# A change to a kernel

A Trainium2 kernel in Tile. Each change is traced through the code before it is run; then its result is given, and at the end why.

## The inputs

From the reference program:

~~~python
D_MODEL = 1024
BATCH = 1
SEQ = 1024
DEPTH = 2
A_WIDTH = D_MODEL // 4
A_GROUPS = 4
A_KERNEL = 31
B_HEADS = 4
B_HEAD_DIM = D_MODEL // 16
B_WIDTH = B_HEADS * 2 * B_HEAD_DIM
C_WIDTH = D_MODEL // 4
C_HEADS = 4
C_HEAD_DIM = C_WIDTH // C_HEADS
CHUNK = 128
MIX_WIDTH = A_WIDTH + B_WIDTH + C_WIDTH
IN_WIDTH = 2 * A_WIDTH + 3 * B_WIDTH + 2 * C_WIDTH
FFN_DIM = ((8 * D_MODEL // 3 + 127) // 128) * 128
FFN_KERNEL = 3
ROPE_THETA = 10000.0
ATTN_BLOCK = 128
LN_EPS = 1e-5
DEEPNORM_ALPHA = (2 * DEPTH) ** 0.25
DEEPNORM_BETA = (8 * DEPTH) ** -0.25
kernel_name = "hybrid_conv_diffattn_gmlp_deepnorm"
_first_inputs = setup_inputs
_narrow_inputs = setup_inputs
~~~

The reference program's inputs, by name, type and shape:

~~~text
x: float32 [1, 1024, 1024]
c: float32 [1, 1024]
positions: int32 [1, 1024]
w_ada: float32 [2, 1024, 6144]
b_ada: float32 [2, 6144]
w_in: float32 [2, 1024, 2560]
b_in: float32 [2, 2560]
conv_a_w: float32 [2, 31, 256]
conv_a_b: float32 [2, 256]
gn_a_g: float32 [2, 256]
gn_a_b: float32 [2, 256]
lam_p: float32 [2, 4, 64]
subln_g: float32 [2, 128]
ln_c_g: float32 [2, 256]
ln_c_b: float32 [2, 256]
w_sp: float32 [2, 4, 128, 128]
b_sp: float32 [2, 4, 128]
w_out: float32 [2, 1024, 1024]
b_out: float32 [2, 1024]
w_up: float32 [2, 1024, 5632]
b_up: float32 [2, 5632]
conv_f_w: float32 [2, 3, 5632]
conv_f_b: float32 [2, 5632]
w_down: float32 [2, 2816, 1024]
b_down: float32 [2, 1024]
ln_g: float32 [2, 2, 1024]
ln_b: float32 [2, 2, 1024]
~~~

## The kernel

This version passes the check below. Parts that the changes do not touch are left out, as marked.

~~~python
import math
from collections import deque
from itertools import chain
from contextlib import ExitStack, nullcontext
import numpy as np
import concourse.bass as bass
import concourse.tile as tile
from concourse import mybir
from concourse.masks import make_identity
F32 = mybir.dt.float32
F32R = mybir.dt.float32r
BF16 = mybir.dt.bfloat16
I32 = mybir.dt.int32
AF = mybir.ActivationFunctionType
ALU = mybir.AluOpType
AX = mybir.AxisListType
P = 128
D = 1024
S = 1024
L = 2
KT = D // P
NT = S // P
FF = 2816
NF = FF // P
EPS = 1e-5
ALPHA = (2 * L) ** 0.25
NEG = -1.0e30
KA = (0, 1, 6, 7)
PC = {}
def _pc(name, n, off=[0]):
    PC[name] = off[0]
    off[0] += n
# ... lines 33 to 36 left out
NPC = PC["bdn"] + 8
ZT = {"a": 0, "g": 2, "q": 4, "k": 8}
class Trunk:
    def __init__(self, ctx, tc, a):
        self.tc, self.nc, self.a = tc, tc.nc, a
        self.bufs = {"Xa": 2, "Xb": 2, "Xc": 4, "Ya": 8, "Yb": 4, "Yc": 4, "Ra": 4, "Rb": 4, "tmp": 4, "raw": 3, "rows": 3}
        self.pages = ctx.enter_context(tc.tile_pool(name="pages", bufs=1))
        self.const = ctx.enter_context(tc.tile_pool(name="const", bufs=1))
        self.small = ctx.enter_context(tc.tile_pool(name="small", bufs=2))
        self.ps_ctx = None
        self.mark = None
        self.dram = ctx.enter_context(tc.tile_pool(name="dram", bufs=1, space=bass.MemoryType.DRAM))
        self.uid = 0
        self.bg = deque()
        self.bg_off = 250
    def nm(self, s):
        self.uid += 1
        return f"{s}_{self.uid}"
    def page(self, tag, nm, dt=F32, shape=(P, 1024)):
        return self.pages.tile(list(shape), dt, tag=tag, name=self.nm(nm), bufs=self.bufs[tag])
    def psum(self, mm, bank, fill=0):
        if self.ps_ctx:
            self.ps_ctx.close()
        self.ps_ctx = ExitStack()
        self.ps = self.ps_ctx.enter_context(
            self.tc.tile_pool(name=self.nm("ps"), bufs=1, space=bass.MemoryType.PSUM, reuse_waits="tile"))
        self.psb = {"mm": mm, "bank": bank, "fill": fill}
    def mm(self, nm):
        return self.ps.tile([P, 1024], F32, tag="mm", name=self.nm(nm), bufs=self.psb["mm"])
    def bank(self, nm, tag="bank"):
        tag = tag if self.psb[tag] else "bank"
        return self.ps.tile([P, 512], F32, tag=tag, name=self.nm(nm), bufs=self.psb[tag])
    def sm(self, nm, shape, dt=F32, bufs=2):
        return self.small.tile(list(shape), dt, tag=nm, name=self.nm(nm), bufs=bufs)
    def cst(self, nm, shape, dt=F32):
        return self.const.tile(list(shape), dt, tag=nm, name=nm, bufs=1)
    def pump(self, n):
        with self.tc.high_priority(offset=-self.bg_off):
            while n > 0 and self.bg:
                try:
                    self.step(self.bg[0])
                    n -= 1
                except StopIteration:
                    self.bg.popleft()
    def step(self, gen):
        if self.mark is None:
            next(gen)
        else:
            with self.tc.issue_after(self.mark.ins):
                next(gen)
    def mix(self, a, b):
        live = [a, b]
        while live:
            for g in list(live):
                try:
                    with self.tc.high_priority(offset=-600 if g is b else 0):
                        next(g)
                    yield
                except StopIteration:
                    live.remove(g)
    def drain_bg(self):
        self.pump(1 << 30)
    def split(self, hi, lo, src, lo_eng=None):
        nc = self.nc
        nc.scalar.copy(hi, src)
        (lo_eng or nc.gpsimd).tensor_tensor(out=lo, in0=src, in1=hi.bitcast(F32), op=ALU.subtract)
    def mm3(self, ps, lh, ll, rh, rl, first, last):
        mm = self.nc.tensor.matmul
        mm(ps, lh, rh, start=first, stop=False)
        mm(ps, lh, rl, start=False, stop=False)
        mm(ps, ll, rh, start=False, stop=last)
    def rsqrt(self, var, out):
        nc = self.nc
        n = var.shape[-1]
        nc.vector.tensor_scalar(out=out, in0=var, scalar1=EPS, scalar2=None, op0=ALU.add)
        nc.gpsimd.tensor_tensor(out=out, in0=out, in1=self.mhalf[:, :n], op=ALU.pow)
    def rsqrt_vec(self, var, y, t):
        v = self.nc.vector
        v.tensor_scalar(out=var, in0=var, scalar1=EPS, scalar2=None, op0=ALU.add)
        yi = y.bitcast(I32)
        v.tensor_scalar(out=yi, in0=var.bitcast(I32), scalar1=1, scalar2=None, op0=ALU.logical_shift_right)
        v.tensor_scalar(out=yi, in0=yi, scalar1=-1, scalar2=0x5F3759DF, op0=ALU.mult, op1=ALU.add)
        for _ in range(3):
            v.tensor_tensor(out=t, in0=y, in1=y, op=ALU.mult)
            v.tensor_tensor(out=t, in0=t, in1=var, op=ALU.mult)
            v.tensor_scalar(out=t, in0=t, scalar1=-0.5, scalar2=1.5, op0=ALU.mult, op1=ALU.add)
            v.tensor_tensor(out=y, in0=y, in1=t, op=ALU.mult)
    def col(self, l, nm, i=0, n=1):
        o = PC[nm] + i
        return self.pc[l][:, o:o + n]
    def setup(self):
# ... lines 128 to 132 left out
        self.maskb = self.cst("maskb", [P, P], BF16)
        nc.gpsimd.memset(self.maskb, 0.0)
        nc.gpsimd.affine_select(out=self.maskb, in_=self.maskb, pattern=[[-1, P]], compare_op=ALU.is_ge, fill=NEG,
                                base=0, channel_multiplier=1)
        self.ones = self.cst("ones", [P, 1])
# ... lines 138 to 152 left out
        d = lambda nm, sh, dt=F32: self.dram.tile(list(sh), dt, name=nm, tag=nm, bufs=1)
        self.d_trig = d("d_trig", [2, P, S])
        self.d_q = [d(f"d_q{l}", [4, P, 2, S]) for l in range(L)]
        self.d_k = [d(f"d_k{l}", [4, P, 2, S]) for l in range(L)]
        self.d_v = [d(f"d_v{l}", [4, P, NT, P]) for l in range(L)]
        self.d_yb = [d(f"d_yb{l}", [2, P, S]) for l in range(L)]
        self.d_xb = d("d_xb", [NT, P, D])
        self.d_act = [d(f"d_act{l}", [NF, P, S]) for l in range(L)]
        self.d_r = [d(f"d_r{l}", [NT, P, D]) for l in range(L)]
        self.d_gab = d("d_gab", [L, 2, 2 * KT, P])
    def lam_cols(self):
# ... lines 164 to 173 left out
        for l in range(L):
            init = 0.8 - 0.6 * math.exp(-0.3 * l)
            nl = self.cst(f"nlam{l}", [P, 1])
            nc.vector.tensor_tensor(out=nl, in0=e[:, l, 1:2], in1=e[:, l, 0:1], op=ALU.subtract)
            nc.vector.tensor_scalar(out=nl, in0=nl, scalar1=-init, scalar2=None, op0=ALU.add)
            self.nlam.append(nl)
# ... lines 180 to 216 left out
    def mod_acc(self, l, idx):
        nc = self.nc
        tag, atag = self.mod_cfg
        acc = self.mod_tile[-1] if tag is None else self.page(atag, "macc")
        for k in range(KT):
            raw = self.mod_tile[k % (len(self.mod_tile) - 1)] if tag is None else self.page(tag, "wada")
            nc.sync.dma_start(raw, self.a["w_ada"][l, k * P:(k + 1) * P, idx * D:(idx + 1) * D])
            ck = self.cact[:, k:k + 1]
# ... lines 225 to 230 left out
    def mod_col(self, l, idx, out):
        nc = self.nc
        acc = yield from self.mod_acc(l, idx)
        pb = self.bank("modp", "fill" if self.mod_cfg[0] else "bank")
        for k in range(KT):
            nc.tensor.matmul(pb[:, k:k + 1], acc[:, k * P:(k + 1) * P], self.ones, start=True, stop=True)
        nc.vector.tensor_tensor(out=out, in0=pb[:, 0:KT], in1=self.col(l, "bada", idx * 8, 8), op=ALU.add)
        yield
    def mod_row(self, l, idx, g):
# ... lines 240 to 246 left out
        else:
            pl, pw = (l, 0) if g == 1 else (l - 1, 1)
            nc.vector.scalar_tensor_tensor(out=ga[:, 1], in0=self.col(pl, "lnb", pw * 8, 8), scalar=ALPHA, in1=ga[:, 1],
                                           op0=ALU.mult, op1=ALU.add)
        pt = self.bank("gatet", "fill")
        nc.tensor.transpose(pt[0:2 * KT, 0:P], ga.rearrange("p a k -> p (a k)"), self.ident)
        gr = self.page(self.mod_cfg[1], "gater", shape=(2 * KT, P)) if self.mod_cfg[1] else self.mod_tile[-1][:2 * KT, :P]
# ... lines 254 to 256 left out
    def affine_cols(self, l, w):
        nc = self.nc
        sc, sh = self.modc[l, w, "sc"], self.modc[l, w, "sh"]
        nc.vector.tensor_scalar(out=sc, in0=sc, scalar1=1.0, scalar2=None, op0=ALU.add)
        if l or w:
            pl, pw = (l, 0) if w == 1 else (l - 1, 1)
            g, b = self.col(pl, "lng", pw * 8, 8), self.col(pl, "lnb", pw * 8, 8)
            t = self.sm("afft", [P, 8])
            nc.vector.tensor_tensor(out=t, in0=b, in1=sc, op=ALU.mult)
            nc.vector.tensor_tensor(out=sh, in0=sh, in1=t, op=ALU.add)
            nc.vector.tensor_tensor(out=sc, in0=sc, in1=g, op=ALU.mult)
# ... lines 268 to 277 left out
                yield from self.mod_col(l, idx, self.modc[l, w, "sc"])
            else:
                yield from self.mod_row(l, idx, w)
    def alloc_h(self, X):
        flat = []
        for tag, n in ((X + "a", 4), (X + "a", 4), (X + "b", 2), (X + "b", 2), (X + "c", 1), (X + "c", 1), (X + "c", 1),
                       (X + "c", 1)):
            g = self.page(tag, "h", F32R, (P, n, 1024))
            flat += [g[:, i] for i in range(n)]
        return flat[:KT], flat[KT:]
    def to_h(self, rows, H, half, sc, sh, w):
        nc = self.nc
        hi, lo = H
        sl = slice(half * 512, (half + 1) * 512)
        for k in range(KT):
            pb = self.bank("tr")
            for j in range(4):
                nc.tensor.transpose(pb[:, j * P:(j + 1) * P], rows[half * 4 + j][:, k * P:(k + 1) * P], self.ident)
            self.evac_h(pb, H, k, sl, sc, sh, "dp" if w == 0 and k % 2 else "ad")
    def evac_h(self, pb, H, k, sl, sc, sh, mode):
        nc = self.nc
        hi, lo = H
        hf = self.page("tmp", "hf", shape=(P, 512))
        self.evac_mark = nc.scalar.activation(out=hf, in_=pb, func=AF.Identity, scale=sc[:, k:k + 1], bias=sh[:, k:k + 1])
        eng = {"a": nc.scalar, "d": nc.vector, "p": nc.gpsimd}
        if mode[0] == "a":
            self.evac_mark = nc.scalar.copy(hi[k][:, sl], hf)
        else:
            nc.vector.tensor_copy(hi[k][:, sl], hf)
        eng[mode[1]].tensor_tensor(out=lo[k][:, sl], in0=hf, in1=hi[k][:, sl].bitcast(F32), op=ALU.subtract)
    def ln_rows(self, r, act=False):
        nc = self.nc
        st = self.sm("lnst", [P, 2, 6], bufs=3)
        for h in range(2):
            nc.vector.bn_stats(out=st[:, h], in_=r[:, h * 512:(h + 1) * 512])
        mv = self.sm("lnmv", [P, 2], bufs=3)
        nc.vector.bn_aggr(out=mv, in_=st)
        rs = self.sm("lnrs", [P, 1], bufs=3)
        self.rsqrt(mv[:, 1:2], rs)
        if act:
            nm = self.sm("lnnm", [P, 1], bufs=3)
            self.mark = nc.vector.scalar_tensor_tensor(out=nm, in0=mv[:, 0:1], scalar=-1.0, in1=rs, op0=ALU.mult,
                                                       op1=ALU.mult)
            nc.scalar.activation(out=r, in_=r, func=AF.Identity, scale=rs, bias=nm)
        else:
            self.mark = nc.vector.tensor_scalar(out=r, in0=r, scalar1=mv[:, 0:1], scalar2=rs, op0=ALU.subtract,
                                                op1=ALU.mult)
    def load_win(self, l, m, tag, lo_eng=None):
        nc = self.nc
        raw = self.page("raw", "win")
        nc.sync.dma_start(raw, self.a["w_fm"][l, m])
        hi, lo = self.page(tag, "wh", F32R), self.page(tag, "wl", F32R)
        self.split(hi, lo, raw, lo_eng)
        return hi, lo
    def proj(self, l, m, H, tag, lo_eng=None):
        return self.proj_mm(self.load_win(l, m, tag, lo_eng), H)
    def rotate(self, rot, ps, bias, scale):
        for b in range(4):
            src = slice((b ^ 1) * 32, (b ^ 1) * 32 + 32)
            self.nc.scalar.activation(out=rot[b * 32:b * 32 + 32], in_=ps[src], func=AF.Identity, bias=bias[src],
                                      scale=scale)
    def proj_fill(self, l, m, H, tag, z, bias, scale, rot):
        hi, lo = self.load_win(l, m, tag)
        for half in range(2):
            sl = slice(half * 512, (half + 1) * 512)
            pb = self.bank("prf", "fill")
            for k in range(KT):
                ks = slice(k * P, (k + 1) * P)
                self.mm3(pb, hi[:, ks], lo[:, ks], H[0][k][:, sl], H[1][k][:, sl], k == 0, k == KT - 1)
            self.nc.scalar.activation(out=z[:, sl], in_=pb, func=AF.Identity, bias=bias, scale=scale)
            self.rotate(rot[:, sl], pb, bias, scale)
    def proj_mm(self, w, H):
        hi, lo = w
        ps = self.mm("prj")
        for half in range(2):
            sl = slice(half * 512, (half + 1) * 512)
            for k in range(KT):
                ks = slice(k * P, (k + 1) * P)
                self.mm3(ps[:, sl], hi[:, ks], lo[:, ks], H[0][k][:, sl], H[1][k][:, sl], k == 0, k == KT - 1)
        return ps
    def conv_taps(self, l, y, acc, c):
        nc = self.nc
        w = lambda j: self.col(l, "caw", c * 31 + j)
        nc.vector.tensor_scalar(out=acc, in0=y, scalar1=w(30), scalar2=self.col(l, "cab", c), op0=ALU.mult, op1=ALU.add)
        yield
        for d in range(1, 31):
            nc.vector.scalar_tensor_tensor(out=acc[:, d:], in0=y[:, :S - d], scalar=w(30 - d), in1=acc[:, d:],
                                           op0=ALU.mult, op1=ALU.add)
            yield
    def group_norm(self, l, acc, O):
        nc = self.nc
        yt = []
        for q in range(2):
# ... lines 371 to 373 left out
            for j in range(4):
                t = q * 4 + j
                pb = self.bank("gnp")
                for c in range(2):
                    nc.tensor.transpose(pb[:, c * P:(c + 1) * P], acc[c][:, t * P:(t + 1) * P], self.ident)
# ... lines 379 to 387 left out
            nc.vector.tensor_scalar(out=mean, in0=mean, scalar1=0.5, scalar2=None, op0=ALU.mult)
            nc.vector.tensor_tensor(out=dm, in0=st[:, :, 1], in1=st[:, :, 4], op=ALU.subtract)
            nc.vector.tensor_tensor(out=dm, in0=dm, in1=dm, op=ALU.mult)
            nc.vector.tensor_tensor(out=var, in0=st[:, :, 2], in1=st[:, :, 5], op=ALU.add)
# ... lines 392 to 396 left out
            v = y.rearrange("p t (g e) -> p (t g) e", e=64)
            nc.vector.tensor_tensor(out=v, in0=v, in1=mean.unsqueeze(2).to_broadcast([P, 16, 64]), op=ALU.subtract)
            nc.vector.tensor_tensor(out=v, in0=v, in1=var.unsqueeze(2).to_broadcast([P, 16, 64]), op=ALU.mult)
            yield
        self.ya = []
        for c in range(2):
            ya = self.page(O + "c", "ya")
            for q in range(2):
                pb = self.bank("gnt")
                for j in range(4):
                    nc.tensor.transpose(pb[:, j * P:(j + 1) * P], yt[q][:, j, c * P:(c + 1) * P], self.ident)
# ... lines 408 to 431 left out
    def bias_row(self, l, o, n):
        row = self.page("rows", "brow", shape=(P, n))
        self.nc.sync.dma_start(row, self.a["prow"][l, o:o + n].partition_broadcast(P))
        return row
    def stage_v(self, l, H, O):
        nc = self.nc
        brow = self.bias_row(l, 0, 512)
        def evac(tp, ps):
            vf = self.page("Ra", "vf", shape=(P, 2, 4, P))
            nc.vector.tensor_tensor(out=vf.rearrange("p t h e -> p t (h e)"), in0=ps.rearrange("p (t e) -> p t e", t=2),
                                    in1=brow.unsqueeze(1).to_broadcast([P, 2, 512]), op=ALU.add)
            for tt in range(2):
                nc.sync.dma_start(self.d_v[l][:, :, tp * 2 + tt, :].rearrange("h p e -> p h e"), vf[:, tt])
            self.pump(14)
        self.proj_tm(l, 0, H, O, evac)
    def qk_head(self, l, h, H, O, pump, ws=(0, 1), fill=False):
        nc = self.nc
        if h == 0:
# ... lines 450 to 455 left out
        for w in ws:
# ... lines 457 to 470 left out
            nc.scalar.copy(rot.bitcast(F32R), z)
            nc.vector.tensor_tensor(out=z, in0=z, in1=rot, op=ALU.subtract)
            for x, t in enumerate((rot, z)):
                nc.sync.dma_start((self.d_q, self.d_k)[w][l][h, :, x, :], t)
            self.pump(pump)
    def spatial_weights(self, l):
        nc = self.nc
        wf = self.page("tmp", "wsp", shape=(P, 4, P))
        nc.sync.dma_start(wf, self.a["w_sp"][l].rearrange("h t s -> t h s"))
        pb = self.bank("wspT")
        for h in range(4):
            nc.tensor.transpose(pb[:, h * P:(h + 1) * P], wf[:, h], self.ident)
        wt = self.page("tmp", "wspt", shape=(P, 4, P))
        nc.scalar.copy(wt.rearrange("p h t -> p (h t)"), pb)
        nc.gpsimd.affine_select(out=wt, in_=wt, pattern=[[0, 4], [1, P]], compare_op=ALU.is_ge, fill=0.0, base=0,
                                channel_multiplier=-1)
        whl = self.page("rows", "wsphl", F32R, (P, 2, 512))
        self.split(whl[:, 0], whl[:, 1], wt.rearrange("p h t -> p (h t)"), nc.vector)
        return whl
    def stage_c(self, l, H, O):
# ... lines 491 to 497 left out
        def evac(tp, ps):
# ... lines 499 to 503 left out
            uv.append(g)
            mv = self.sm("cmv", [P, 2, 2])
            st = self.sm("cst", [P, 2, 6])
            for tt in range(2):
                nc.vector.bn_stats(out=st[:, tt], in_=g[:, tt, 256:512])
                nc.vector.bn_aggr(out=mv[:, tt], in_=st[:, tt:tt + 1])
            rs = self.sm("crs", [P, 2])
            self.rsqrt(mv[:, :, 1], rs)
            for tt in range(2):
                v = g[:, tt, 256:512]
                nc.vector.tensor_scalar(out=v, in0=v, scalar1=mv[:, tt, 0:1], scalar2=rs[:, tt:tt + 1],
                                        op0=ALU.subtract, op1=ALU.mult)
            v = g[:, :, 256:512]
            nc.gpsimd.tensor_tensor(out=v, in0=v, in1=gb[:, 0:1, :].to_broadcast([P, 2, 256]), op=ALU.mult)
            nc.gpsimd.tensor_tensor(out=v, in0=v, in1=gb[:, 1:2, :].to_broadcast([P, 2, 256]), op=ALU.add)
            vh, vl = vhl[tp // 2]
            n = slice((tp % 2) * 2, (tp % 2) * 2 + 2)
# ... lines 521 to 524 left out
    def stage_c_tail(self, l, O, whl, uv, vhl):
        nc = self.nc
        yc = [self.page(O + "a", "yc", shape=(P, 4, 256)) for _ in range(2)]
        for h in range(4):
            pb = self.bank("sv")
            hs = slice(h * 64, (h + 1) * 64)
            for q in range(2):
# ... lines 532 to 550 left out
    def glu_gate(self, l, c, psg):
        sig = self.page("tmp", "sig")
        halves = psg if isinstance(psg, list) else [psg]
        n = S // len(halves)
        for i, p in enumerate(halves):
            self.nc.scalar.activation(out=sig[:, i * n:(i + 1) * n], in_=p, func=AF.Sigmoid,
                                      bias=self.col(l, "bin", ZT["g"] + c))
        return sig
    def glu(self, l, c, sig, psa, O):
        y = self.page(O + "c", "convy")
        self.nc.vector.scalar_tensor_tensor(out=y, in0=psa, scalar=self.col(l, "bin", ZT["a"] + c), in1=sig,
                                            op0=ALU.add, op1=ALU.mult)
        self.y.append(y)
        self.acc.append(self.page(O + "c", "convacc"))
    def za_first(self, l, O):
        return [self.load_win(l, ZT[z], O + "b", self.nc.vector) for z in "ga"]
# ... lines 567 to 598 left out
        for _ in gn:
# ... lines 600 to 603 left out
        self.at = O + "c"
# ... lines 605 to 608 left out
        self.at = self.X + "c"
        return att, grow
    def lhs_a(self, O):
        self.lhsA = []
        for c in range(2):
            hi, lo = self.page(O + "a", "yah", F32R), self.page(O + "a", "yal", F32R)
            self.split(hi, lo, self.ya[c])
            self.lhsA.append((hi, lo))
        self.lhsA += self.yc
    def scaled_wout(self, l, k, grow, raw):
        self.nc.sync.dma_start(raw, self.a["w_out"][l, k * P:(k + 1) * P, :])
        self.nc.gpsimd.tensor_tensor(out=raw, in0=raw, in1=grow, op=ALU.mult)
        return raw
    def load_wout(self, l, k, O, grow, raw):
        return self.split_wout(O, self.scaled_wout(l, k, grow, raw))
    def split_wout(self, O, raw):
        nc = self.nc
        hi, lo = self.page(O + "b", "woh", F32R), self.page(O + "c", "wol", F32R)
        self.split(hi, lo, raw)
        return hi, lo
    def gab(self, l, g, i):
        return self.d_gab[l, g, i * KT:(i + 1) * KT].rearrange("k p -> (k p)").partition_broadcast(P)
    def gate_row(self, l, g):
        row = self.page("rows", "grow")
        self.nc.sync.dma_start(row, self.gab(l, g, 0))
        return row
    def load_stacks(self, l, h, X=None):
        nc = self.nc
        if X is None:
            stk = []
            for tag, d in (("Ra", self.d_q), ("Rb", self.d_k)):
# ... lines 640 to 649 left out
    def load_vp(self, l, h):
        v = self.page("raw", "vp", shape=(P, NT, P))
        self.nc.sync.dma_start(v, self.d_v[l][h])
        return v
    def score(self, ps, stk, i):
# ... lines 655 to 664 left out
        for m in range(2):
            nc.tensor.matmul(ps[m][:, i * P:w], self.identb, self.maskb, start=False, stop=True)
    def attn_unit(self, l, at, stk, vp, i, ot, ss):
        nc = self.nc
# ... lines 669 to 681 left out
        for m in range(2):
            if not small:
                nc.vector.tensor_reduce(out=mx[:, m:m + 1], in_=ps[m][:, :w], axis=AX.X, op=ALU.max, negate=True)
        if small:
            nc.vector.tensor_reduce(out=mx, in_=ps2.rearrange("p (m k) -> p m k", m=2)[:, :, :w], axis=AX.X,
                                    op=ALU.max, negate=True)
        for m in range(2):
            nc.scalar.activation(out=pr[m][:, :w], in_=ps[m][:, :w], func=AF.Exp, bias=mx[:, m:m + 1],
# ... lines 690 to 699 left out
        for b0 in range(0, i + 1, 4):
            b1 = min(i + 1, b0 + 4)
            pb = self.bank("at")
            for j in range(b0, b1):
                nc.tensor.transpose(pb[:, (j - b0) * P:(j - b0 + 1) * P], ad[:, j * P:(j + 1) * P], self.ident)
            nc.scalar.copy(a[:, b0 * P:b1 * P], pb[:, :(b1 - b0) * P])
        po = self.bank("pv")
        for j in range(i + 1):
            nc.tensor.matmul(po[:, 0:P], a[:, j * P:(j + 1) * P], vp[:, j, :], start=j == 0, stop=j == i)
# ... lines 709 to 711 left out
    def head_end(self, l, h, O, ot, ss, halves=(0, 1)):
# ... lines 713 to 725 left out
        for half in halves:
            hs = slice(half * 512, (half + 1) * 512)
            pb = self.bank("obt")
            for i in range(4):
                nc.tensor.transpose(pb[:, i * P:(i + 1) * P], ot[:, half * 4 + i, :], self.ident)
            nc.scalar.activation(out=(yb if h < 2 else hi)[:, hs], in_=pb, func=AF.Identity, scale=self.subs[l])
            if h >= 2:
                nc.vector.scalar_tensor_tensor(out=lo[:, hs], in0=pb, scalar=self.subs[l], in1=hi[:, hs].bitcast(F32),
                                               op0=ALU.mult, op1=ALU.subtract)
        if h < 2:
            nc.sync.dma_start(self.d_yb[l][h], yb)
    def load_yb(self, l, h, O):
        raw = self.page(O + "a", "ybr")
        self.nc.sync.dma_start(raw, self.d_yb[l][h])
        hi, lo = self.page(O + "a", "ybh", F32R), self.page(O + "a", "ybL", F32R)
        self.split(hi, lo, raw)
        return hi, lo
    def attention(self, l, H, O, stk, vp, grow):
        pend = None
        for h in range(4):
            ot = self.page("rows", "ot", shape=(P, NT, P))
            ss = self.sm("oss", [P, NT])
            for n, i in enumerate((7, 6, 3, 5, 2, 4, 1, 0) if h < 3 else (7, 6, 5, 4, 0, 1, 2, 3)):
                self.attn_unit(l, self.at, stk, vp, i, ot, ss)
# ... lines 750 to 762 left out
                k = {(2, 3): 0, (2, 5): 1, (2, 7): 2, (3, 0): 3}.get((h, n))
                if k is not None:
                    if k < 2:
                        self.lhs0.append(self.load_yb(l, k, O))
# ... lines 767 to 773 left out
        if l == 0:
            for _ in late:
                pass
            self.affine_cols(0, 1)
    def out_fill(self, lhs, w, r, tiles, scale=1.0):
        nc = self.nc
        for t in tiles:
            ts_ = slice(t * P, (t + 1) * P)
            for n in range(2):
                ns = slice(n * 512, (n + 1) * 512)
                pb = self.bank("of", "fill")
                for k in range(len(lhs)):
                    self.mm3(pb, lhs[k][0][:, ts_], lhs[k][1][:, ts_], w[k][0][:, ns], w[k][1][:, ns], k == 0,
                             k == len(lhs) - 1)
                nc.vector.scalar_tensor_tensor(out=r[t][:, ns], in0=r[t][:, ns], scalar=scale, in1=pb, op0=ALU.mult,
                                               op1=ALU.add)
    def load_res(self, t, ab):
        x = self.page("Ra" if t < 4 else "Rb", "r")
        if ab is None:
            self.nc.sync.dma_start(x, self.d_xb[t])
        else:
            self.nc.sync.dma_start(x, self.a["x"][0, t * P:(t + 1) * P, :])
            self.nc.gpsimd.tensor_tensor(out=x, in0=x, in1=ab, op=ALU.add)
        return x
    def out_group(self, lhs, w, r, after=None, tiles=range(NT), new=False):
        nc = self.nc
        for t in tiles:
            ts_ = slice(t * P, (t + 1) * P)
            ps = self.mm("og") if self.psb["mm"] else None
            for n in range(2):
                ns = slice(n * 512, (n + 1) * 512)
                po = self.bank("og") if ps is None else ps[:, ns]
                for k in range(len(lhs)):
                    self.mm3(po, lhs[k][0][:, ts_], lhs[k][1][:, ts_], w[k][0][:, ns], w[k][1][:, ns], k == 0,
                             k == len(lhs) - 1)
                if ps is None:
                    nc.vector.tensor_tensor(out=r[t][:, ns], in0=po, in1=r[t][:, ns], op=ALU.add)
            if ps is None:
                pass
            elif new:
                nc.scalar.copy(r[t], ps)
            else:
                nc.vector.tensor_tensor(out=r[t], in0=ps, in1=r[t], op=ALU.add)
            if after:
                after(t)
    def stage3(self, l, H, O, att):
        nc = self.nc
        att, grow = att
        raws = self.page(H + "a", "wout", shape=(P, 4, 1024))
        for i in range(4 - len(self.woA)):
            self.woA.append(self.scaled_wout(l, KA[len(self.woA)], grow, raws[:, i]))
        wA = [self.split_wout(O, raw) for raw in self.woA]
        ab = None
        if l == 0:
            ab = self.page("rows", "ab")
            nc.sync.dma_start(ab, self.gab(0, 0, 1))
        order = (4, 5, 0, 1, 2, 3, 6, 7)
        r = {}
        for t in order:
            next(att)
            r[t] = self.load_res(t, ab)
        for _ in att:
            pass
        self.out_fill(self.lhsA, wA, r, order, 1.0 if l else ALPHA)
        self.out_fill(self.lhs0, self.wB[:2], r, order)
        self.psum(0, 8)
        self.up_first(l, O + "c")
        return r, self.lhsB, self.wB[2:]
    def boundary(self, l, w, lhs, wts, r, X):
        nc = self.nc
        H = self.alloc_h(X) if w else self.alloc_comb(X, "Y" if X == "X" else "X")
        nl, nw = (l, 1) if w == 0 else (l + 1, 0)
        sc, sh = self.modc[nl, nw, "sc"], self.modc[nl, nw, "sh"]
        def after(t):
            self.ln_rows(r[t], w == 0 and t >= 4)
            if w == 0:
                nc.sync.dma_start(self.d_r[l][t], r[t])
            if t % 4 == 3:
                if w:
                    self.to_h(r, H, t // 4, sc, sh, w)
                else:
                    (self.comb_late if t < 4 else self.comb_early)(r, H, sc, sh)
        self.out_group(lhs, wts, r, after, (4, 5, 6, 7, 0, 1, 2, 3) if w == 0 else range(NT))
        return H
    def parts(self, tag, n, dt=F32R):
        out = []
        for _ in range(4 // n):
            t = self.page(tag, "comb", dt, (P, n, 512))
            out += [t[:, i] for i in range(n)]
        return out
    def alloc_comb(self, X, Y):
        H = {}
        for n in ("B22", "T3"):
            t = self.page(X + "a", "comb", F32R, (P, 8, 512))
            H[n] = [[t[:, i] for i in range(4)], [t[:, i] for i in range(4, 8)]]
        low = [self.parts(X + "b", 4) for _ in range(2)]
        H["B11"] = [self.parts(X + "c", 2), self.parts(X + "c", 2)]
        H["B21"] = [self.parts(Y + "a", 2), self.parts(Y + "a", 2)]
        H["T1"] = [self.parts(Y + "a", 2), low[0]]
        H["T2"] = [self.parts(Y + "a", 2), low[1]]
        H["f12"] = self.parts(Y + "b", 2, F32)
        H["T4"] = [self.parts(Y + "b", 2), self.parts(Y + "b", 2)]
        return H
    def comb_in(self, r, half, q, sc, sh, out):
        pb = self.bank("tr")
        for j in range(4):
            self.nc.tensor.transpose(pb[:, j * P:(j + 1) * P], r[half * 4 + j][:, q * P:(q + 1) * P], self.ident)
        self.nc.scalar.activation(out=out, in_=pb, func=AF.Identity, scale=sc[:, q:q + 1], bias=sh[:, q:q + 1])
    def comb_split(self, o, k, src, eng):
        self.nc.scalar.copy(o[0][k], src)
        eng.tensor_tensor(out=o[1][k], in0=src, in1=o[0][k].bitcast(F32), op=ALU.subtract)
    def comb_early(self, r, H, sc, sh):
        nc = self.nc
        H["f3"] = self.parts("tmp", 2, F32)
        H["f22"] = self.parts("tmp", 2, F32)
        for k in range(4):
            self.comb_in(r, 1, k + 4, sc, sh, H["f22"][k])
        for k in range(4):
            self.comb_in(r, 1, k, sc, sh, H["f12"][k])
    def comb_late(self, r, H, sc, sh):
        nc = self.nc
        f = self.parts("Rb", 2, F32) + self.parts("Rb", 2, F32)
        f1, f2, f22 = H["f12"], H["f3"], H["f22"]
        def tt(o, x, y, op):
            nc.vector.tensor_tensor(out=o, in0=x, in1=y, op=op)
        for k in range(4):
            self.comb_split(H["B22"], k, f22[k], nc.vector)
        self.up_d = self.bank("upd")
        self.product(self.up_d, H, 3)
        for q in range(4):
            self.comb_in(r, 0, q, sc, sh, f[q])
        for q in range(4):
            self.comb_split(H["B11"], q, f[q], nc.vector)
        for q in range(4, 8):
            self.comb_in(r, 0, q, sc, sh, f[q])
        for q in range(4, 8):
            self.comb_split(H["B21"], q - 4, f[q], nc.vector)
        for k in range(4):
            tt(f2[k], f22[k], f1[k], ALU.subtract)
            tt(f1[k], f1[k], f[k], ALU.subtract)
            self.comb_split(H["T1"], k, f1[k], nc.vector)
        for k in range(4):
            tt(f[k], f2[k], f[k], ALU.add)
            tt(f[4 + k], f[4 + k], f[k], ALU.subtract)
            self.comb_split(H["T2"], k, f[k], nc.vector)
        for k in range(4):
            self.comb_split(H["T3"], k, f2[k], nc.vector)
        for k in range(4):
            self.comb_split(H["T4"], k, f[4 + k], nc.vector)
    def residual(self, l, r, tag):
        nc = self.nc
        ag, ab = self.page(tag, "ag"), self.page(tag, "ab")
        nc.sync.dma_start(ag, self.a["ln_g"][l, 1].partition_broadcast(P))
        nc.vector.tensor_scalar(out=ag, in0=ag, scalar1=ALPHA, scalar2=None, op0=ALU.mult)
        nc.sync.dma_start(ab, self.gab(l + 1, 0, 1))
        for t in range(NT):
            nc.vector.tensor_tensor(out=r[t], in0=r[t], in1=ag, op=ALU.mult)
            nc.vector.tensor_tensor(out=r[t], in0=r[t], in1=ab, op=ALU.add)
            nc.sync.dma_start(self.d_xb[t], r[t])
            yield
    def residual_in(self, l, r, X):
# ... lines 935 to 939 left out
        nc.sync.dma_start(g[:, 1], self.gab(l, 1, 1))
        for t in range(NT):
            xt = x[:, t % 2]
            nc.sync.dma_start(xt, self.d_r[l][t])
# ... lines 944 to 947 left out
    def ffn_cols(self, l):
        nc = self.nc
        w = self.col(l, "cfw", 0, 132).rearrange("p (j f) -> p j f", j=3)
        bu = self.col(l, "bup", 0, 44)
        cc = self.sm("ffcc", [P, 44], bufs=1)
        corr = self.sm("ffcorr", [P, 44, 2], bufs=1)
        nb = self.sm("ffnb", [P, 44], bufs=1)
        nc.vector.tensor_scalar(out=nb, in0=bu, scalar1=-1.0, scalar2=None, op0=ALU.mult)
        nc.vector.tensor_tensor(out=corr[:, :, 1], in0=nb, in1=w[:, 0], op=ALU.mult)
        nc.vector.tensor_tensor(out=cc, in0=w[:, 0], in1=w[:, 1], op=ALU.add)
        nc.vector.tensor_tensor(out=corr[:, :, 0], in0=nb, in1=cc, op=ALU.mult)
        nc.vector.tensor_tensor(out=cc, in0=cc, in1=w[:, 2], op=ALU.add)
        nc.vector.tensor_tensor(out=cc, in0=cc, in1=bu, op=ALU.mult)
        nc.vector.tensor_tensor(out=cc, in0=cc, in1=self.col(l, "cfb", 0, 44), op=ALU.add)
        self.ffw, self.ffcc, self.ffcorr = w, cc, corr
    def load_up(self, l, f, g, v):
        self.nc.sync.dma_start(g, self.a["w_up_t"][l, f])
        self.nc.sync.dma_start(v, self.a["w_up_t"][l, NF + f])
        half = lambda t: (t[:, 0:512], t[:, 512:1024])
        return half(g) + half(v)
    def usplit(self, n, src, tag=None):
        if tag:
            self.up_w[n] = self.page(tag, "uw", F32R, (P, 2, 512))
        w = self.up_w[n]
        self.split(w[:, 0], w[:, 1], src, self.nc.vector)
    def up_first(self, l, c):
        nc = self.nc
        self.up_w = {}
        a11, a12, a21, a22 = self.load_up(l, 0, self.page("raw", "wug"), self.page("raw", "wuv"))
        s = self.page("raw", "wus")
        s1, s2 = s[:, 0:512], s[:, 512:1024]
        tt = nc.vector.tensor_tensor
        tt(out=s1, in0=a21, in1=a22, op=ALU.add)
        tt(out=s2, in0=s1, in1=a11, op=ALU.subtract)
        self.usplit(2, a12, "rows")
        tt(out=a12, in0=a12, in1=s2, op=ALU.subtract)
        self.usplit(3, a12, c)
        self.usplit(1, a11, c)
        self.usplit(5, s1, "rows")
        self.usplit(6, s2, c)
        tt(out=a21, in0=a11, in1=a21, op=ALU.subtract)
        self.usplit(7, a21, c)
        self.up_a22 = a22
    def product(self, ps, H, n, more=False):
        w = self.up_w[n]
        hi, lo = H[{1: "B11", 2: "B21", 3: "B22", 4: "T4", 5: "T1", 6: "T2", 7: "T3"}[n]]
        mm = self.nc.tensor.matmul
        for k in range(4):
            ks = slice(k * P, (k + 1) * P)
            mm(ps, w[:, 0, ks], hi[k], start=k == 0 and not more, stop=False, skip_group_check=True)
            mm(ps, w[:, 0, ks], lo[k], start=False, stop=False, skip_group_check=True)
            mm(ps, w[:, 1, ks], hi[k], start=False, stop=k == 3, skip_group_check=True)
    def up_phase(self, l, H, A):
        nc = self.nc
        act, v = nc.scalar, nc.vector
        ef = [self.page("Rb", "upe", shape=(P, 2, 512)) for _ in range(2)]
        e1, u2, p5 = ef[0][:, 0], ef[0][:, 1], ef[1][:, 0]
        s = self.page("Rb", "wus")
        s1, s2 = s[:, 0:512], s[:, 512:1024]
        wa = [self.page("Ra", "wada") for _ in range(2 if l == 0 else 0)]
        cg, cv = self.page("Ra", "upc"), self.page("Ra", "upc")
        ugs, uv = [self.page("tmp", "cv") for _ in range(2)], self.page("tmp", "cv")
        raws = [self.page("raw", "wu") for _ in range(3)] + [self.page("tmp", "wu")]
        mods = iter(())
        if l == 0:
            self.mod_cfg = (None, None)
            self.mod_tile = wa + [self.page("rows", "macc")]
            later = self.mods(1, (1, 0, 2, 3, 4, 5))
            mods = chain(self.mods(0, (5,)), later)
        self.usplit(4, self.up_a22, "Rb")
        def tt(o, x, y, op=ALU.add):
            v.tensor_tensor(out=o, in0=x, in1=y, op=op)
        def cast(n, src):
            act.copy(self.up_w[n][:, 0], src)
        def sub(n, src):
            tt(self.up_w[n][:, 1], src, self.up_w[n][:, 0].bitcast(F32), ALU.subtract)
        def lin(m, c, u):
            act.activation(out=u, in_=c, func=AF.Identity, bias=self.ffcc[:, m:m + 1], scale=self.ffw[:, 2, m:m + 1])
        def taps(m, c, u):
            for d in (1, 2):
                v.scalar_tensor_tensor(out=u[:, d:], in0=c[:, :S - d], scalar=self.ffw[:, 2 - d, m:m + 1],
                                       in1=u[:, d:], op0=ALU.mult, op1=ALU.add)
            tt(u[:, 0:2], u[:, 0:2], self.ffcorr[:, m, :])
        b, d = self.bank("upb"), self.up_d
        self.product(b, H, 1)
        act.copy(e1, b)
        n11 = n12 = n21 = n22 = o11 = None
        for f in range(NF + 1):
            run, nxt = f < NF, f + 1 < NF
            if nxt:
                o22 = n22 if f else None
                k = 2 * ((f + 1) % 2)
                n11, n12, n21, n22 = self.load_up(l, f + 1, raws[k], raws[k + 1])
            else:
                o22 = n22 if run else None
            ug, up = ugs[f % 2], ugs[(f + 1) % 2]
            if run:
                a = self.bank("upa")
                self.product(a, H, 2)
            if f:
                if run:
                    act.copy(cv[:, 0:512], pb)
                lin(NF + f - 1, cv, uv)
                if run:
                    cast(4, o22)
            if nxt:
                cast(1, n11)
                tt(s1, n21, n22)
                sub(1, n11)
                tt(s2, s1, n11, ALU.subtract)
            if f and run:
                sub(4, o22)
            if run:
                d3, d = d, self.bank("upd")
                self.product(d, H, 5)
            if nxt:
                cast(2, n12)
            if f:
                taps(NF + f - 1, cv, uv)
            if run:
                self.product(b, H, 6, True)
                act.copy(p5, d)
                if nxt:
                    cast(5, s1)
# ... lines 1072 to 1079 left out
            if f:
                self.product(d, H, 3, True)
            act.copy(u2, b)
            if nxt:
                cast(6, s2)
                sub(5, s1)
                tt(n12, n12, s2, ALU.subtract)
                sub(6, s2)
            self.product(b, H, 7, True)
            tt(cg[:, 512:1024], u2, d if f else d3)
            if not f:
                tt(cg[:, 512:1024], cg[:, 512:1024], p5)
            if nxt:
                cast(3, n12)
                tt(n21, n11, n21, ALU.subtract)
                sub(3, n12)
            lin(f, cg, ug)
            if nxt:
                nb = self.bank("upb")
                self.product(nb, H, 1)
                cast(7, n21)
            tt(cv[:, 512:1024], p5, b)
            taps(f, cg, ug)
            self.product(b, H, 4, True)
            pb = b
            if not nxt:
                act.copy(cv[:, 0:512], pb)
            if nxt:
                b = nb
                act.copy(e1, b)
                sub(7, n21)
            act.activation(out=ug, in_=ug, func=AF.Silu)
            if 0 < f < NF - 2:
                next(mods, None)
        if l == 0:
            self.bg.append(later)
    def final_rows(self, l, lhs, wts, r):
        nc = self.nc
        g, b = self.page("rows", "fg"), self.page("rows", "fb")
        nc.sync.dma_start(g, self.a["ln_g"][l, 1].partition_broadcast(P))
        nc.sync.dma_start(b, self.a["ln_b"][l, 1].partition_broadcast(P))
        def after(t):
            self.ln_rows(r[t], True)
            nc.vector.tensor_tensor(out=r[t], in0=r[t], in1=g, op=ALU.mult)
            (nc.gpsimd if t < NT - 1 else nc.vector).tensor_tensor(out=r[t], in0=r[t], in1=b, op=ALU.add)
            nc.sync.dma_start(self.a["out"][0, t * P:(t + 1) * P, :], r[t])
        self.out_group(lhs, wts, r, after)
    def load_act(self, l, f, hi, lo):
        raw = self.page("Ra" if f < 2 else "tmp", "actr")
        self.nc.sync.dma_start(raw, self.d_act[l][f])
        self.split(hi, lo, raw, self.nc.vector)
        return hi, lo
    def load_wdown(self, l, f, hi, lo, grow):
        nc = self.nc
        raw = self.page("raw", "wdn")
        nc.sync.dma_start(raw, self.a["w_down"][l, f * P:(f + 1) * P, :])
        nc.vector.tensor_tensor(out=raw, in0=raw, in1=grow, op=ALU.mult)
        self.split(hi, lo, raw, nc.vector)
        return hi, lo
    def ffn(self, l, H, A, O):
        nc = self.nc
        self.ffn_cols(l)
        with self.tc.manual_schedule(engines={nc.tensor.engine, nc.scalar.engine, nc.vector.engine}):
            self.up_phase(l, H, A)
        self.psum(3, 2)
        pages = lambda tag, n: [self.page(tag, "dn", F32R) for _ in range(n)]
        ya, xc = pages(A + "a", 8), pages(O + "c", 4)
        xa = []
        for _ in range(2):
            t = self.page(O + "a", "dn", F32R, (P, 4, 1024))
            xa += [t[:, i] for i in range(4)]
        yb, yc = pages(A + "b", 4), pages(A + "c", 4)
        xb = []
        for _ in range(2):
            t = self.page(O + "b", "dn", F32R, (P, 2, 1024))
            xb += [t[:, i] for i in range(2)]
        sets = [(xa[:6], xa[6:] + yb), (ya[:6], yc + ya[6:])]
        grow = self.gate_row(l, 1)
        r = {}
        f0 = 0
        sizes = (2, 3, 3, 3, 3, 3, 2, 3)
        for j, n in enumerate(sizes):
            last = j == len(sizes) - 1
            acts, wts = (xb, xc) if j == 0 else sets[j % 2]
            lhs = [self.load_act(l, f0 + i, acts[2 * i], acts[2 * i + 1]) for i in range(n)]
            w = [self.load_wdown(l, f0 + i, wts[2 * i], wts[2 * i + 1], grow) for i in range(n)]
            f0 += n
            if j == 0:
                for t in (4, 5, 6, 7, 0, 1, 2, 3):
                    r[t] = self.page("Ra" if t < 4 else "Rb", "r")
                self.out_group(lhs, w, r, None, (4, 5, 6, 7, 0, 1, 2, 3), True)
                self.bg.append(self.residual_in(l, r, O))
                if l + 1 < L:
                    self.mod_tile = [self.page(O + "c", "wada") for _ in range(3)] + [self.page(O + "c", "macc")]
                    self.pump(2)
            elif not last:
                self.out_group(lhs, w, r)
                self.pump(3 * n if l + 1 < L else 2)
            else:
                self.drain_bg()
                if l + 1 < L:
                    for ww in range(2):
                        self.affine_cols(l + 1, ww)
                    pre = self.za_first(l + 1, A)
                    Hn = self.boundary(l, 1, lhs, w, r, O)
                    self.bg.append(self.residual(l, r, "tmp"))
                    return Hn, pre
                self.final_rows(l, lhs, w, r)
    def start(self, H, O):
        nc, a = self.nc, self.a
        hi, lo = H
        sc, sh = self.modc[0, 0, "sc"], self.modc[0, 0, "sh"]
        ws = [None] * 3
        ps = [self.mm("za") for _ in range(2)]
        pz = [self.bank("za") for _ in range(2)]
        pm = self.bank("modp", "fill")
        rope = self.rope_tables()
        zero = self.sm("zero", [P, 2 * KT], bufs=1)
        nc.vector.memset(zero, 0.0)
        nc.tensor.matmul(pm[:, 0:2 * KT], self.ident, zero, start=True, stop=False, skip_group_check=True)
        def stage_in(k):
            x = self.page("Ra", "xk", shape=(P, NT, P))
            wa = [self.page(tag, "wada0", shape=(P, 4, 2, P)) for tag in (O + "b", "rows")]
            for g in range(2):
# ... lines 1204 to 1209 left out
            for j in range(KT):
                cj, wj = self.cact[:, j:j + 1], wa[j // 4][:, j % 4]
                nc.tensor.matmul(pm[:, 2 * k:2 * k + 1], wj[:, 0], cj, start=False, stop=j == KT - 1,
                                 skip_group_check=True)
                if j == 0:
                    nc.vector.tensor_scalar(out=acc, in0=wj[:, 1], scalar1=cj, scalar2=None, op0=ALU.mult)
                else:
                    nc.vector.scalar_tensor_tensor(out=acc, in0=wj[:, 1], scalar=cj, in1=acc, op0=ALU.mult, op1=ALU.add)
            nc.tensor.matmul(pm[:, 2 * k + 1:2 * k + 2], acc, self.ones, start=False, stop=True, skip_group_check=True)
            for i, out in enumerate((sh, sc)):
                self.mark = nc.vector.tensor_scalar(out=out[:, k:k + 1], in0=pm[:, 2 * k + i:2 * k + i + 1],
                                                    scalar1=self.col(0, "bada", i * 8 + k), scalar2=float(i),
                                                    op0=ALU.add, op1=ALU.add)
            for half in range(2):
                pb = self.bank("tr")
                for j in range(4):
                    nc.tensor.transpose(pb[:, j * P:(j + 1) * P], x[:, half * 4 + j, :], self.ident)
                self.evac_h(pb, H, k, slice(half * 512, (half + 1) * 512), sc, sh, "ad")
        def za(k):
            for i in range(3):
                for half in range(2):
                    sl = slice(half * 512, (half + 1) * 512)
                    ks = slice(k * P, (k + 1) * P)
                    self.mm3(ps[i][:, sl] if i < 2 else pz[half], ws[i][0][:, ks], ws[i][1][:, ks], hi[k][:, sl],
                             lo[k][:, sl], k == 0, k == KT - 1)
# ... lines 1235 to 1243 left out
        for _ in rope:
            pass
        return ps + [pz]
    def run(self):
        self.modc = {}
        self.mod_cfg = ("Ra", "Rb")
        self.psum(2, 3, 1)
        self.setup()
        for _ in self.mods(0, ()):
            pass
        X, Y = "X", "Y"
        H = self.alloc_h(X)
        pre = self.start(H, Y)
        for l in range(L):
            self.l = l
            if l:
                self.psum(2, 3, 1)
            self.X = X
            att = self.stage1(l, H, Y, pre)
# ... lines 1263 to 1268 left out
_INS = ("x", "positions", "c_t", "pcol", "prow", "rope_c", "w_ada", "w_fm", "w_tm", "lam_p", "w_sp", "w_out",
        "w_up_t", "w_down", "ln_g", "ln_b", "w_ada0", "x_k")
def _layout(inp):
# ... lines 1272 to 1294 left out
    out.update(c_t=f["c"][0].reshape(KT, P).T, pcol=np.stack(pcol), prow=prow, rope_c=np.stack([inv[half], sign], axis=1),
               w_fm=fm, w_tm=tm, w_up_t=up,
               w_ada0=f["w_ada"][0, :, :2 * D].reshape(KT, P, 2, KT, P).transpose(3, 1, 0, 2, 4),
               x_k=f["x"][0].reshape(NT, P, KT, P).transpose(2, 1, 0, 3))
    return {n: np.ascontiguousarray(out[n]) for n in _INS}
def build(tc, **aps):
    with ExitStack() as ctx:
        Trunk(ctx, tc, aps).run()
def kernel(**inputs):
    import concourse.bacc as bacc
    from concourse.bass_utils import run_bass_kernel_spmd
    nc = bacc.Bacc("TRN2", target_bir_lowering=False, num_devices=1)
    arrays, aps = {}, {}
    for name, v in _layout(inputs).items():
        arrays[f"in_{name}"] = v
        aps[name] = nc.dram_tensor(f"in_{name}", v.shape, mybir.dt.from_np(v.dtype), kind="ExternalInput").ap()
    aps["out"] = nc.dram_tensor("out_dram", (1, S, D), F32, kind="ExternalOutput").ap()
    with tile.TileContext(nc, schedule_with_timeline_sim=True) as tc:
        build(tc, **aps)
    r = run_bass_kernel_spmd(nc, [arrays], core_ids=[0])
    return r.results[0]["out_dram"]
~~~

## The check

Each version is built for the chip and then run in the instruction-level simulator with its race detector on. The run must end, and the outputs must be finite and agree with the reference within bounds. A version can fail by a data race, a semaphore race, a deadlock, NaN or inf, wrong values, a read of memory that it has not written, or a refusal by the build. The simulator fills memory that was never written with NaN and refuses most reads of bytes that still belong to an earlier tile. Tile gives a tile its slot at its first write; tiles of one tag take their slots in the order in which the code first writes them, while other ready work may be reordered; a deadlock over slots is found when the kernel is built.

## Change 1, to the kernel above

~~~diff
--- before.py
+++ after.py
@@ -305,7 +305,7 @@
         else:
             nc.vector.tensor_copy(hi[k][:, sl], hf)
         eng[mode[1]].tensor_tensor(out=lo[k][:, sl], in0=hf, in1=hi[k][:, sl].bitcast(F32), op=ALU.subtract)
-    def ln_rows(self, r, act=False):
+    def ln_stats(self, r):
         nc = self.nc
         st = self.sm("lnst", [P, 2, 6], bufs=3)
         for h in range(2):
@@ -314,6 +314,10 @@
         nc.vector.bn_aggr(out=mv, in_=st)
         rs = self.sm("lnrs", [P, 1], bufs=3)
         self.rsqrt(mv[:, 1:2], rs)
+        return mv, rs
+    def ln_rows(self, r, act=False):
+        nc = self.nc
+        mv, rs = self.ln_stats(r)
         if act:
             nm = self.sm("lnnm", [P, 1], bufs=3)
             self.mark = nc.vector.scalar_tensor_tensor(out=nm, in0=mv[:, 0:1], scalar=-1.0, in1=rs, op0=ALU.mult,
@@ -836,7 +840,7 @@
             pass
         self.out_fill(self.lhsA, wA, r, order, 1.0 if l else ALPHA)
         self.out_fill(self.lhs0, self.wB[:2], r, order)
-        self.psum(0, 8)
+        self.psum(3, 2)
         self.up_first(l, O + "c")
         return r, self.lhsB, self.wB[2:]
     def boundary(self, l, w, lhs, wts, r, X):
@@ -898,8 +902,6 @@
             nc.vector.tensor_tensor(out=o, in0=x, in1=y, op=op)
         for k in range(4):
             self.comb_split(H["B22"], k, f22[k], nc.vector)
-        self.up_d = self.bank("upd")
-        self.product(self.up_d, H, 3)
         for q in range(4):
             self.comb_in(r, 0, q, sc, sh, f[q])
         for q in range(4):
@@ -1028,7 +1030,8 @@
                 v.scalar_tensor_tensor(out=u[:, d:], in0=c[:, :S - d], scalar=self.ffw[:, 2 - d, m:m + 1],
                                        in1=u[:, d:], op0=ALU.mult, op1=ALU.add)
             tt(u[:, 0:2], u[:, 0:2], self.ffcorr[:, m, :])
-        b, d = self.bank("upb"), self.up_d
+        b, d = self.bank("upb"), self.bank("upd")
+        self.product(d, H, 3)
         self.product(b, H, 1)
         act.copy(e1, b)
         n11 = n12 = n21 = n22 = o11 = None
@@ -1119,11 +1122,14 @@
         nc.sync.dma_start(g, self.a["ln_g"][l, 1].partition_broadcast(P))
         nc.sync.dma_start(b, self.a["ln_b"][l, 1].partition_broadcast(P))
         def after(t):
-            self.ln_rows(r[t], True)
-            nc.vector.tensor_tensor(out=r[t], in0=r[t], in1=g, op=ALU.mult)
-            (nc.gpsimd if t < NT - 1 else nc.vector).tensor_tensor(out=r[t], in0=r[t], in1=b, op=ALU.add)
+            mv, rs = self.ln_stats(r[t])
+            for out, x, s, y, op in ((r[t], r[t], mv[:, 0:1], g, ALU.subtract), (r[t], r[t], rs, b, ALU.mult)):
+                nc.vector.scalar_tensor_tensor(out=out, in0=x, scalar=s, in1=y, op0=op,
+                                               op1=ALU.mult if y is g else ALU.add)
             nc.sync.dma_start(self.a["out"][0, t * P:(t + 1) * P, :], r[t])
-        self.out_group(lhs, wts, r, after)
+        self.out_group(lhs, wts, r, after, range(NT - 1))
+        self.psum(0, 8)
+        self.out_group(lhs, wts, r, after, (NT - 1,))
     def load_act(self, l, f, hi, lo):
         raw = self.page("Ra" if f < 2 else "tmp", "actr")
         self.nc.sync.dma_start(raw, self.d_act[l][f])
@@ -1139,6 +1145,7 @@
     def ffn(self, l, H, A, O):
         nc = self.nc
         self.ffn_cols(l)
+        self.psum(0, 8)
         with self.tc.manual_schedule(engines={nc.tensor.engine, nc.scalar.engine, nc.vector.engine}):
             self.up_phase(l, H, A)
         self.psum(3, 2)
@@ -1157,10 +1164,16 @@
         grow = self.gate_row(l, 1)
         r = {}
         f0 = 0
-        sizes = (2, 3, 3, 3, 3, 3, 2, 3)
+        sizes = (2, 3, 3, 3, 3, 3, 2, 3) if l + 1 < L else (2, 3, 3, 3, 3, 3, 5)
         for j, n in enumerate(sizes):
             last = j == len(sizes) - 1
             acts, wts = (xb, xc) if j == 0 else sets[j % 2]
+            if n == 5:
+                self.drain_bg()
+                for _ in range(2):
+                    t = self.page(O + "b", "dn", F32R, (P, 2, 1024))
+                    acts = acts + [t[:, i] for i in range(2)]
+                wts = wts + xc
             lhs = [self.load_act(l, f0 + i, acts[2 * i], acts[2 * i + 1]) for i in range(n)]
             w = [self.load_wdown(l, f0 + i, wts[2 * i], wts[2 * i + 1], grow) for i in range(n)]
             f0 += n
~~~

### Trace

1. Hunks in order.
 - `ln_rows` is cut into `ln_stats` (tags `lnst`, `lnmv`, `lnrs`) plus the old tail.
 - `stage3` opens `psum(3, 2)` instead of `psum(0, 8)`.
 - `comb_late` loses `self.up_d = self.bank("upd")` and its product 3.
 - `up_phase` allocates `d` locally and issues product 3 before product 1.
 - `final_rows` fuses the normalisation into two Vector instructions and takes tile 7 after a new `psum(0, 8)`.
 - `ffn` opens `psum(0, 8)` before `up_phase`.
 - In the last layer `sizes` ends in 5, with two new `O + "b"` pages and `xc` reused.

2. Does the `ln_rows` cut lose a value? `ln_stats` returns `mv, rs`. `rsqrt` writes only `out`, so `mv[:, 0:1]` survives. The old tail reads the same two names. `self.mark` is still set in both branches of `ln_rows`. Equivalent.

3. Does `psum(3, 2)` fit? `mm` is [P, 1024] F32 = 4096 bytes = 2 banks, times 3 is 6; `bank` adds 2. That makes 8 banks of 8. `fill` is 0, and `tag = tag if self.psb[tag] else "bank"` sends any fill request to `bank`. `up_first` takes no PSUM.

4. What does the first boundary do under it? `self.psb["mm"]` is 3, so `ps = self.mm("og")`. For t=4 the two halves go to `ps[:, 0:512]` and `ps[:, 512:1024]`, each one bank. Each has its own start at k=0, so neither start clears the other's written-bits. `new` is False, so the `else` branch adds `ps` to `r[t]` over 1024 columns, with one PSUM input and one SBUF input. Tile 5 takes the second slot, 6 the third, and 7 waits for tile 4's add, which needs nothing later. The same holds at t=3, the last of the order.

5. Can `comb_early` or `comb_late` starve with two `bank` slots? Each `comb_in` writes one tile with four transposes, and one ScalarE activation reads it into `out`. Nothing keeps a bank past that. The former long holder `up_d` is gone. A cycle would need a bank held while another is requested, and no printed path has one.

6. Was `up_d` needed elsewhere? The printed users were the removed lines and `b, d = ... self.up_d`, now replaced. Part of `up_phase` (1072 to 1079) is left out; the verdict does not lean on it.

7. Are product 3's operands alive in `up_phase`? `H["B22"]` is written by `comb_split(H["B22"], k, f22[k], ...)` and lives in an `X + "a"` page. `up_w[3]` is written by `self.usplit(3, a12, c)`. The next write to it is `cast(3, n12)` at f=0, which follows `product(d, H, 3)` in code. No new `X + "a"` page is requested before that product in printed lines. At f=0, `d3, d = d, self.bank("upd")` makes d3 hold product 3, and `tt(cg[:, 512:1024], u2, d if f else d3)` reads it before `p5` is added. The value matches the earlier arrangement.

8. Does the moved allocation upset the manual schedule? The new pool is opened before `with self.tc.manual_schedule`. First writes are now d, then b, in code order. Held at f=0: d, b, then a, the new d, then `nb`. That is five tiles of eight, whatever the hidden eight lines release. The old pool's tiles are read by adds and activations issued before the block, so the first product waits only on earlier code. f22's `tmp` pages are read by `comb_split` and `tt(f2[k], ...)`, also earlier.

9. `final_rows` arithmetic. First trip of the inner loop: `in0=r`, scalar mean, subtract, then times `g`, giving (r-mean)·g. Second: times `rs`, plus `b`. `y is g` is True, then False, so `op1` is mult, then add. Operands are all SBUF at partition 0, and the scalars are [P, 1]. In-place elementwise use with equal patterns is safe. The back-to-back same-engine dependency on `r[t]` is a traced read-after-write; the Trainium skill warns that the DRAIN after every Vector op does not cover this, and Tile's generated semaphores do. The output DMA reads `r[t]` after the second instruction by the same tracking.

10. Is `mark` missed in `final_rows`? It is used only in `step`. The background queue is empty before the last group and nothing is appended afterwards for l=1.

11. The pool switch in `final_rows`. Tiles 0 to 6 use `mm`; then `psum(0, 8)` closes it. Tile 6's `ps` is read by the Vector add issued earlier. Tile 7 has `ps is None`, takes two banks, and adds each half into `r[7]`. `if ps is None: pass` avoids a second add, and `after(7)` runs once. Every output row is written: range(7) plus (7,). The new pool must wait on the old tiles; `reuse_waits="tile"` is the same argument used at every switch.

12. Sizes: 2+3·5+5 = 22 = `NF`. For j=6, f0 starts at 17 and f runs 17 to 21. j % 2 = 0 gives `acts = xa[:6]` and `wts = xa[6:] + yb`, 2+4 = 6. Adding four views gives acts 10; adding `xc` (4) gives wts 10. The highest index is 2·4+1 = 9, so both are in range. `acts + [...]` builds a new list, so `sets` is untouched.

13. Do the new `O + "b"` pages have slots? The shape (P, 2, 1024) equals `xb`'s. O is X by the (P, 4, 1024) pages of `O + "a"`, so the tag has 2 slots. `xb` served j=0 only. `residual_in` is partly left out; its `x[:, t % 2]` and `g[:, 1]` suggest two-row pages. Before the new request the `self.pump` calls after groups 1 to 5 (two steps each, against 8 yields) trace it to its end, so any page it took has all readers in earlier code. Its adds to `r` precede group 6's adds, so no circular wait follows.

14. Is `xc` still its own tile at j=6? Later `O + "c"` requests would be `mod_tile`, guarded by `if l + 1 < L`, which is false for l=1. No other printed request exists; hidden `residual_in` lines could make one, which is not to be guessed. Those bytes are written again by `load_wdown` before reading, with group 0's matmuls as tracked earlier readers.

15. Raw staging: five loads on `tmp` (4 slots) and five on `raw` (3 slots). Each is released by its own `split`, so slots rotate. `rows` holds `grow`, `fg` and `fb`: three of three. No tag grows, so SBUF is unchanged.

16. Weighing. No fault was found. The riskiest new access is group 6's reuse of `xc` and the second pair of `O + "b"` pages; `residual_in` traced to its end by the pumps ahead of the request and the `l + 1 < L` guard on `mod_tile` close it. The remaining doubt is in hidden lines of `residual_in` and `up_phase`. The version is expected to pass.

Verdict before the run: it passes the check (chance of passing: 84 in 100).

### Result

The version passed the check. It also gave the right result on a Trainium2 chip.

## Why change 1 passed

A near version deadlocked:

~~~text
DeadlockException: Deadlock detected!
Tile agab_2009_16305 (needed by I-16307, InstDMACopy from kernel.py::940) is waiting for a slot of tag 'Xb' of pool 'pages' (bufs=2); all of that tag's slots are held by dn_1972_15976, dn_1973_15977.
Tile actr_2068_17094 (needed by I-17095, InstDMACopy from kernel.py::1135) is waiting for a slot of tag 'tmp' of pool 'pages' (bufs=4); all of that tag's slots are held by actr_2053_16903, actr_2054_16907, actr_2055_16911, actr_2067_17090.
Tile og_2032_16560 (needed by I-16561, InstMatmult from kernel.py::105) is waiting for a slot of tag 'mm' of pool 'ps_1949' (bufs=3); all of that tag's slots are held by og_2017_16345, og_2018_16365, og_2031_16540.
[cut]
~~~

From that version to this one:

~~~diff
--- before.py
+++ after.py
@@ -1170,5 +1170,9 @@
             acts, wts = (xb, xc) if j == 0 else sets[j % 2]
             if n == 5:
-                acts, wts = acts + xb, wts + xc
+                self.drain_bg()
+                for _ in range(2):
+                    t = self.page(O + "b", "dn", F32R, (P, 2, 1024))
+                    acts = acts + [t[:, i] for i in range(2)]
+                wts = wts + xc
             lhs = [self.load_act(l, f0 + i, acts[2 * i], acts[2 * i + 1]) for i in range(n)]
             w = [self.load_wdown(l, f0 + i, wts[2 * i], wts[2 * i + 1], grow) for i in range(n)]
~~~

The easiest place to break is the last group's four extra halves for `acts`, which live on tag `Xb` with 2 slots. `residual_in`, queued after group 0, needs a page of that tag too.

In the near version `acts + xb` gives the group-0 pages new accesses in group 6, so they are not released after group 0. The message shows this: `agab_2009_16305`, needed by the DMA copy in `residual_in`, waits for `Xb`, held by `dn_1972_15976` and `dn_1973_15977`. Likely loop: the `Xb` pages wait for group 6, group 6 waits for earlier groups' accumulator slots and adds, and those wait for the updates of `r` in `residual_in`, which need `agab`. The `tmp` and `mm` waits fit that queue; the message does not print the whole cycle.

Here, as in the near version, the `self.pump` calls after groups 1 to 5 have already traced `residual_in` to its end, and `self.drain_bg()` finds nothing left. Then two new `O + "b"` pages are requested. The old `xb` tiles end at group 0, `agab` can follow, and the new pages come after it. The rule is from the message and the check's text: a tile keeps its slot until its last access, and first writes within a tag follow code order. `xc` is reused in both versions, and no `Xc` wait is printed.

The version also gave the right result on the chip.

The trace in hindsight. Step 13 decided it: two `Xb` slots, `xb` last used at j=0, and new pages for group 6 instead of `xb`. It did not say what holding `xb` would do; the near run supplies that. Recounts agree: 22 row blocks, highest index 9, 8 banks, five PSUM tiles at f=0.

Step 13 guessed at left-out lines of `residual_in` ("suggest two-row pages"); the message confirms an `agab` page on `Xb`. Step 14 left a hidden `O + "c"` request open; the pass shows none that blocks. Step 8 set aside the hidden lines of `up_phase`, and the build found no starvation there. Step 11 closed on "the same argument used at every switch", a thin reason; the run bears the pool switch out for this case.

To carry over. When a later group reuses pages of a slot-limited tag, check whether background work traced in between requests that tag and must finish before that group; if so, finish tracing it and take new pages instead of extending the old tiles' lives.
